# A change to a kernel

A Trainium2 kernel in raw Bass. Each change is traced through the code before it is run; then its result is given, and at the end why.

## The inputs

From the reference program:

~~~python
D_MODEL = 1024
BATCH = 1
SEQ = 1024
DEPTH = 1
GLA_HEADS = 4
GLA_DK = 64
GLA_DV = 128
GLA_QK_DIM = GLA_HEADS * GLA_DK
GLA_V_DIM = GLA_HEADS * GLA_DV
GATE_RANK = 16
GATE_NORMALIZER = 16.0
CHUNK = 64
CONV_DIM = 512
CONV_WIDTH = 3
IN_SPLITS = (GLA_QK_DIM, GLA_QK_DIM, GLA_V_DIM, GLA_V_DIM, GATE_RANK, CONV_DIM, CONV_DIM, CONV_DIM)
IN_DIM = sum(IN_SPLITS)
MIX_DIM = GLA_V_DIM + CONV_DIM
FFN_HIDDEN = int(math.ceil(8 * D_MODEL / 3 / 256) * 256)
PLE_DIM = 256
NORM_EPS = 1e-6
D_MIX = D_MODEL
HEAD_DIM = 64
W_A = D_MIX // 4
W_B = D_MIX // 4
W_C = D_MIX - W_A - W_B
N_HEADS_A = W_A // HEAD_DIM
N_Q_HEADS = W_C // HEAD_DIM
GQA_GROUP = 4
N_KV_HEADS = N_Q_HEADS // GQA_GROUP
KV_W = N_KV_HEADS * HEAD_DIM
CHUNK_2 = 128
CONV_WIDTH_2 = 31
CONV_PAD = CONV_WIDTH_2 // 2
WINDOW = 128
BLOCK = 128
N_BUCKETS = 32
MAX_DISTANCE = 128
LN_EPS = 1e-5
NEG_INF = -1e30
DEEPNORM_ALPHA = (2 * DEPTH) ** 0.25
DEEPNORM_BETA = (8 * DEPTH) ** -0.25
def setup_inputs(seed=0):
    out = dict(first_inputs(seed))
    for name, value in second_inputs(seed + 1).items():
        if name != "x":
            out[name + "_2"] = value
    return out
def setup_inputs(seed=0):
    import zlib
    import numpy as np
    out = dict(_drawn_inputs(seed))
    spreads = {}
    factors = {'b_gate': 3.565,
     'gn_g': 3.135,
     'ln3_g': 8.0,
     'ln_in_b_2': 2.77,
     'gmlp_ln_g_2': 8.0,
     'gmlp_ln_b_2': 51.005,
     'b_spatial_2': 6.169,
     'conv_b_2': 8.0,
     'conv_ln_g_2': 8.0,
     'conv_ln_b_2': 39.028,
     'attn_sink_2': 64.0,
     'rel_bias_2': 5.439,
     'post_ln_b_2': 2.737}
    for name, (base, spread) in spreads.items():
        noise = np.random.default_rng([zlib.crc32(name.encode()), seed]).standard_normal(out[name].shape)
        drawn = base * np.exp(spread * noise) if base else spread * noise
        out[name] = __import__('jax').numpy.asarray(drawn.astype(out[name].dtype))
    for name, factor in factors.items():
        out[name] = (out[name] * factor).astype(out[name].dtype)
    return out
~~~

## The kernel

This version passes the check below. Parts that the changes do not touch are left out, as marked.

~~~python
import math
from contextlib import ExitStack
import concourse.bass as bass
from concourse import mybir
import numpy as np
F32 = mybir.dt.float32
F32R = mybir.dt.float32r
I32 = mybir.dt.int32
ALU = mybir.AluOpType
ACT = mybir.ActivationFunctionType
AX_X = mybir.AxisListType.X
P = 128
T = 1024
HT = 512
D = 1024
KT = D // P
SLOT = KT * P
GLA_H, DK, DV = 4, 64, 128
QK_TILES = GLA_H * DK // P
NCH = T // P
LEVELS = 7
GROUPS1 = 3
RANK = 16
# ... lines 24 to 32 left out
BAND = 3 * P
# ... lines 34 to 62 left out
PARTS = KT - 1
class Tick:
    def __init__(self, eng, sem):
        self.eng, self.sem, self.base, self.k, self.i, self.per = eng, sem, 0, 0, None, 0
    def enter(self, i, per, start=0):
        self.base, self.k, self.i, self.per, self.start = self.base + self.k - start * per, 0, i, per, start
# ... lines 69 to 78 left out
    def wait(self, value=None):
        self.eng.wait_ge(self.sem, self.now() if value is None else value)
def build(nc, x_t, p_t, weights, vec, w_gate_up, consts, masks, onehot, window, rel_bias, w_sp, rows, b_sp, bias_scratch,
          out):
    with ExitStack() as ctx:
        def sem(name):
            return ctx.enter_context(nc.semaphore(name))
# ... lines 86 to 88 left out
        def at(name, kb, shape, dt=F32):
# ... lines 90 to 95 left out
        R = at("R", 184, [P, T])
        sq = at("sq", 188, [P, 2, T])
        acc = at("acc", 196, [P, T])
        C0 = 200
        ident = at("ident", C0, [P, P])
        ones = at("ones", C0 + 0.5, [P, P])
# ... lines 102 to 116 left out
        E = at("E", 104, [P, LEVELS + 2, QK_TILES, P])
# ... lines 118 to 124 left out
        on = at("on", 198, [P, GLA_H, DV])
# ... lines 126 to 134 left out
        acc2 = at("acc2", 120, [P, T])
        mean = at("mean", 124, [P, T])
# ... lines 137 to 141 left out
        acc3, mean2 = at("acc3", 32, [P, T]), at("mean2", 36, [P, T])
# ... lines 143 to 152 left out
        bias = [at("bias0", 8, [P, 4, BAND]), at("bias1", 24, [P, 4, BAND])]
# ... lines 154 to 170 left out
        G = [ctx.enter_context(nc.psum_tensor(f"G{i}", [P, T], F32)) for i in range(2)]
        U = ctx.enter_context(nc.psum_tensor("U", [P, 4, HT], F32))
        U01 = U[:, 0:2, :].rearrange("p a n -> p (a n)")
        U23 = U[:, 2:4, :].rearrange("p a n -> p (a n)")
        S_bank = [U[:, 0, :], U[:, 1, :], G[1][:, 0:HT], G[1][:, HT:T]]
        vec_in, const_in, const2_in, bias_in, x_back, p_in, stored, fvec_out = map(
            sem, ("vec_in", "const_in", "const2_in", "bias_in", "x_back", "p_in", "stored", "fvec_out"))
        x_in = [sem(f"x_in{k}") for k in range(KT)]
        w_in = [sem(f"w_in{u}") for u in range(2)]
        w_hi_done, w_split, w_used = map(sem, ("w_hi_done", "w_split", "w_used"))
        acc_done = sem("acc_done")
        acc_free = [sem(f"acc_free{u}") for u in range(2)]
        op_hi, op_lo = sem("op_hi"), sem("op_lo")
        sq_done, sum_done = sem("sq_done"), sem("sum_done")
        stat_done, root_done, norm_done = map(sem, ("stat_done", "root_done", "norm_done"))
        act_tick, dve_tick = sem("act_tick"), sem("dve_tick")
        f_done, fv_done, ones_done, low_done = map(sem, ("f_done", "fv_done", "ones_done", "low_done"))
        logit_done, sp_done, la_done, cum_done, vtr_done, V_done, sg_done = map(
            sem, ("logit_done", "sp_done", "la_done", "cum_done", "vtr_done", "V_done", "sg_done"))
        D_done, E_done, K_done, kdt_done, kdT_done, lvl_done, lvl_used = map(
            sem, ("D_done", "E_done", "K_done", "kdt_done", "kdT_done", "lvl_done", "lvl_used"))
        o_done, kv_done, st_done, rt_done, on_done, ot_done, out_free, cu_done, tap_done = map(
# ... lines 193 to 198 stand in the diff
            sem, ("yb_done", "avt_done", "avtok_done", "bag_done", "vrt_done", "vn_done", "mixa_done", "ua_done",
                  "cvt_done", "Vt_done"))
        csum_done, cstat, cmean, cd_done, csq, crt, cn_done, csilu, cs_done = map(
            sem, ("csum_done", "cstat", "cmean", "cd_done", "csq", "crt", "cn_done", "csilu", "cs_done"))
        k0_done, k_hi_done, q_hi_done = map(sem, ("k0_done", "k_hi_done", "q_hi_done"))
        k_lo_done = [sem(f"k_lo_done{g}") for g in range(2)]
        qs_done, s_done, sb_done, nm_done, p_done, es_done, pt_done, pT_done, pv_done, oN_done, oT_done, yc_done = map(
            sem, ("qs_done", "s_done", "sb_done", "nm_done", "p_done", "es_done", "pt_done", "pT_done", "pv_done",
                  "oN_done", "oT_done", "yc_done"))
# ... lines 208 to 213 stand in the diff
            return range(3 * grp, min(3 * grp + 3, LEVELS + 1))
        def col(name, j=0):
            return vecs[:, bass.ds(VEC[name] + j, 1)]
        def f(ap):
            return ap.bitcast(F32)
# ... lines 219 to 221 left out
        def _(sp):
# ... lines 223 to 230 left out
            small = [(ones, consts[:, P:2 * P]), (oneh, onehot), (relb, rel_bias), (win, window), (ident, consts[:, 0:P]),
                     (tri, consts[:, 2 * P:3 * P]), (wgu, w_gate_up)]
            for dst, src in small:
                sp.dma_start(dst[:, :], src).then_inc(const_in, 16)
# ... lines 235 to 247 left out
        def keys_lo(eng, g):
            own, other = rows_of(g)
            eng.wait_ge(k_hi_done, 2 * g + 2)
            eng.tensor_tensor(k_lo[g][own, :], ck[own, :], f(k_hi[g][own, :]), ALU.subtract).then_inc(k_lo_done[g], 1)
            eng.wait_ge(k_lo_done[g], 1)
            eng.tensor_tensor(k_lo[g][other, :], ck[own, :], f(k_hi[g][own, :]), ALU.subtract).then_inc(k_lo_done[g], 1)
        @block.gpsimd
        def _(pool):
            def split(u, s, dst, wait=True):
                pool.wait_ge(w_in[u], s * 8 + (16 if u == 0 else 8))
                if wait:
# ... lines 259 to 261 left out
                pool.tensor_scalar(hi, raw[:, u, :], 1.0, None, ALU.mult).then_inc(w_hi_done, 1)
                pool.wait_ge(w_hi_done, s + 1)
                pool.tensor_tensor(lo, raw[:, u, :], f(hi), ALU.subtract).then_inc(w_split, 1)
            bufs = [(w_hi[:, u, :], w_lo[:, u, :]) for u in range(2)]
            split(0, 0, bufs[0], wait=False)
            split(1, 1, bufs[1], wait=False)
# ... lines 268 to 270 left out
            def subtract_mean(n, m):
                pool.wait_ge(mean_done, n)
                for k in range(KT // 2, KT):
                    pool.tensor_tensor(h[:, k, :], h[:, k, :], m[:, :], ALU.subtract).then_inc(cen_done, 1)
            subtract_mean(2, mean)
            split(0, S_IN2 + 1, bufs[0])
            split(1, S_IN2 + 2, (w3_hi[:, :], w3_lo[:, :]), wait=False)
# ... lines 278 to 304 left out
        def _(pe):
            def three(u, c, n, g, hi, lo, k, start, stop, first=False, last=None):
                wh, wl = (w[:, c * P:(c + 1) * P] for w in ((w_hi[:, u, :], w_lo[:, u, :]) if u < 2 else (w3_hi, w3_lo)))
                for w, x, s0, s1 in ((wh, hi, start, False), (wh, lo, False, False), (wl, hi, False, stop)):
                    for b in range(2):
                        mm = pe.matmul(G[g][:, b * HT:(b + 1) * HT], w, x[:, k, b * HT:(b + 1) * HT], start=s0, stop=s1)
                        if first:
                            mm.then_inc(w_used, 1)
                            first = False
                if last is not None:
                    mm.then_inc(last, 1)
            def gemm(u, s, a, g, hi, lo, op=None, free=True, before=None):
# ... lines 317 to 319 left out
                for k in range(KT):
# ... lines 321 to 324 left out
                    three(u, k, KT, g, hi, lo, k, k == 0, k == KT - 1,
                          first=(k == 0 and not (isinstance(s, int) and s == 0)),
# ... lines 327 to 335 left out
            def sums(dst, src, what=stat_done, start=True, stop=True, used=False):
                for b in range(2):
                    mm = pe.matmul(dst[:, b * HT:(b + 1) * HT], ones[:, :], src[:, b * HT:(b + 1) * HT],
                                   start=start, stop=stop)
                    if used and b == 0:
                        mm.then_inc(w_used, 1)
                if stop:
                    mm.then_inc(what, 1)
# ... lines 344 to 354 left out
            for c in range(NCH):
                mm = pe.matmul(U[:, c // 2, c % 2 * 256:c % 2 * 256 + 256], glT[0:RANK + 1, c * P:(c + 1) * P], wgu[:, :],
                               start=True, stop=True)
            mm.then_inc(logit_done, 1)
            def turn_v(j):
                pe.wait_ge(acc_free[1], j + S_VG // 2 + 1)
                for c in range(NCH):
                    mm = pe.transpose(U01[:, c * P:(c + 1) * P], vT[:, c * P:(c + 1) * P], ident[:, :])
# ... lines 363 to 365 left out
            for j in range(QK_TILES):
                for c in range(NCH):
                    mm = pe.matmul(U[:, 2 * j + c // 4, c % 4 * P:(c % 4 + 1) * P], la[:, c, j * P:(j + 1) * P], tri[:, :],
# ... lines 369 to 381 left out
            with pe.Fori(0, 2) as i:
# ... lines 383 to 392 left out
                def scores(m, grp):
# ... lines 394 to 397 left out
                    if grp == GROUPS1 - 1:
                        pe.wait_ge(st_done, c + 1)
                        for j in range(QK_TILES):
                            mm = pe.transpose(U[:, 3, j * P:(j + 1) * P], E[:, LEVELS, j, :], ident[:, :])
                        mm.then_inc(kdt_done, 1)
                    pe.wait_ge(lvl_used, GROUPS1 * c + grp + 1)
                    for l in levels(grp):
                        at_col = l % 3 * P
                        if l < LEVELS:
                            for j in range(QK_TILES):
                                mm = pe.matmul(U[:, j, at_col:at_col + P], E[:, l, j, :], qt[:, l, j, :, :].rearrange("p r n -> p (r n)"),
                                          start=True, stop=True)
                            continue
                        for hd in range(GLA_H):
                            r, j = slice(64 * (hd % 2), 64 * (hd % 2) + 64), hd // 2
                            mm = pe.matmul(U[:, hd % 2, at_col + j * P:at_col + (j + 1) * P], kc[r, j, :], qc[r, j, :], start=True, stop=True)
                    mm.then_inc(lvl_done, 1)
                def outputs(m):
# ... lines 416 to 419 left out
                    for j in range(QK_TILES):
                        pe.matmul(U[:, 2, j * 2 * DV:(j + 1) * 2 * DV], qh[:, m % 2, j, :], state[:, j, :],
                                  start=True, stop=False)
                        for r in range(2):
                            hd = 2 * j + r
                            vv = V[:, bass.ds(c, 1), hd * DV:(hd + 1) * DV].rearrange("p a n -> p (a n)")
                            mm = pe.matmul(U[:, 2, hd * DV:(hd + 1) * DV], Ssb[:, m % 2, r, j, :], vv, start=False, stop=(r == 1))
                    mm.then_inc(o_done, 1)
                    for j in range(QK_TILES):
                        vv = V[:, bass.ds(c, 1), j * 2 * DV:(j + 1) * 2 * DV].rearrange("p a n -> p (a n)")
                        mm = pe.matmul(U[:, 3, j * 2 * DV:(j + 1) * 2 * DV], kdT[:, j, :], vv, start=True, stop=True)
                    mm.then_inc(kv_done, 1)
                def turn_o(m):
                    pe.wait_ge(on_done, 4 * i + m + 1)
                    for hd in range(GLA_H):
                        mm = pe.transpose(U[:, 2, hd * P:(hd + 1) * P], on[:, hd, :], ident[:, :])
                    mm.then_inc(ot_done, 1)
# ... lines 437 to 446 left out
            for n, k in enumerate(order):
                pe.wait_ge(op_lo, KT + n + 1)
                three(1, k, KT, 1, B_hi, B_lo, k, n == 0, n == KT - 1, first=(n == 0),
# ... lines 450 to 454 left out
            def up(s, a, first=False):
                for n in range(4):
                    u = (n + 1) % 2
                    gemm(u, s + n, a + (n + 1) // 2, u, A_hi, A_lo, op=2 * KT if first and n == 0 else None)
                    if first and n == 0:
                        pe.wait_ge(sum_done, 2 * KT)
                        sums(U01, acc)
# ... lines 462 to 465 left out
            up(S_FFN, C_FFN // 2, first=True)
# ... lines 467 to 475 left out
            pe.wait_ge(sum_done, 3 * KT)
            sums(U01, acc)
            gemm4(0, S_PROJ + 1, C_PROJ // 2 + 2, 1, p_hi, p_lo, 0)
            gemm(1, S_PLE, C_PLE // 2, 1, A_hi, A_lo, op=3 * KT)
            gemm(0, S_PLE + 1, C_PLE // 2 + 1, 0, A_hi, A_lo)
# ... lines 481 to 499 stand in the diff
            a2 = C_IN2 // 2
            for k in range(KT):
                for u in (1, 0):
                    if k == 0:
                        pe.wait_ge(w_split, S_IN2 + 2 - u)
                        pe.wait_ge(acc_free[u], a2 + 1 - u)
                    pe.wait_ge(op_lo, 4 * KT + k + 1)
                    three(u, k, KT, u, B_hi, B_lo, k, k == 0, k == KT - 1, first=(k == KT - 1 and u == 0),
# ... lines 508 to 516 left out
            for j in range(2):
                for c in range(NBLK):
                    mm = pe.transpose((U01, U23)[j][:, c * P:(c + 1) * P], avT[:, j, c * P:(c + 1) * P], ident[:, :])
            mm.then_inc(avt_done, 1)
# ... lines 521 to 523 left out
            sums(U01, t1, cstat)
# ... lines 525 to 527 left out
            sums(U23, t1, cstat)
# ... lines 529 to 531 left out
            for c in range(NBLK):
                mm = pe.transpose(U01[:, c * P:(c + 1) * P], cvT[:, c * P:(c + 1) * P], ident[:, :])
            mm.then_inc(cvt_done, 1)
# ... lines 535 to 538 left out
            for j in range(2):
                if j == 0:
                    dst = U23
                else:
                    dst = U01
                    pe.wait_ge(Vt_done, 1)
                for c in range(NBLK):
                    for r in range(2):
                        hd = 2 * j + r
                        mm = pe.matmul(dst[64 * r:64 * r + 64, c * P:(c + 1) * P], vn[:, c, hd * HD:(hd + 1) * HD],
                                       wsp[:, hd, :], start=True, stop=True)
                mm.then_inc(mixa_done, 1)
# ... lines 551 to 564 left out
            def turn_weights(n, par, hd, nkb):
# ... lines 566 to 569 left out
                for kb in range(nkb):
                    mm = pe.transpose(G[0][:, hd % 2 * HT + kb * P:hd % 2 * HT + (kb + 1) * P],
                                      sS[:, par, hd, kb * P:(kb + 1) * P], ident[:, :])
                mm.then_inc(pt_done, 1)
            def values(n, par, hd, nkb, kb0):
# ... lines 575 to 578 left out
                for kb in range(nkb):
                    vv = Vt[:, bass.ds(kb0 + kb, 1), (hd // 4) * HD:(hd // 4) * HD + HD].rearrange("p a n -> p (a n)")
                    mm = pe.matmul(U[:, 2 + par, c0:c0 + HD], pT[:, hd % 2, kb, :], vv, start=(kb == 0), stop=(kb == nkb - 1))
                mm.then_inc(pv_done, 1)
            def turn_att(n, par):
                pe.wait_ge(oN_done, n + 1)
                for j in range(4):
                    mm = pe.transpose(U[:, 2 + par, j * P:(j + 1) * P], oN[:, j * P:(j + 1) * P], ident[:, :])
                mm.then_inc(oT_done, 1)
# ... lines 588 to 608 left out
                weigh(2 * i + 1, 1, 3, 2 * i, BAND), weigh(2 * i + 2, 0, 3, 2 * i + 1, BAND)
            weigh(5, 1, 3, 4, 2 * P), weigh(6, 0, 3, 5), weigh(7, 1, 2, 6), turn_att(7, 1)
            gemm(1, S_OUT2, C_OUT2 // 2, 1, B_hi, B_lo, op=5 * KT)
            gemm(0, S_OUT2 + 1, C_OUT2 // 2 + 1, 0, B_hi, B_lo)
            gemm(1, S_OUT2 + 2, C_OUT2 // 2 + 1, 1, B_hi, B_lo, before=lambda: shift_sum(PARTS + 1, acc3))
            gemm(0, S_OUT2 + 3, C_OUT2 // 2 + 2, 0, B_hi, B_lo)
# ... lines 615 to 621 stand in the diff
            def squares(src, u, last_wait, scale=1.0):
                act.wait_ge(sum_done, last_wait)
                act.nop(nofuse=True)
                act.activation(sq[:, u, :], src, ACT.Square, scale=scale).then_inc(sq_done, 1)
            act.wait_ge(vec_in, 16)
            for k in range(KT):
                act.wait_ge(x_in[k], 16)
                act.activation(A_hi[:, k, :], h[:, k, :], ACT.Copy, scale=col("ln1", k)).then_inc(op_hi, 1)
# ... lines 630 to 634 left out
            def root(n, src, scale, eps, dst=R, at_stat=None):
                act.wait_ge(stat_done, at_stat)
                act.activation(dst[:, :], src, ACT.Sqrt, bias=col(eps), scale=scale).then_inc(root_done, 1)
            root(1, U01, 1.0 / D, "eps", at_stat=1)
# ... lines 639 to 641 left out
            act.dma_start(bias_scratch, fvec[:, :].unsqueeze(1).broadcast_to([HEADS2, P, 512])).then_inc(fvec_out, 16)
            act.wait_ge(fvec_out, 16)
            logits = U[:, :, :].rearrange("p a n -> p (a n)")
# ... lines 645 to 647 left out
            tick.wait()
            tick(act.activation(sp_flat, sp_flat, ACT.Exp, scale=-1.0))
            tick.wait()
            act.activation(sp_flat, sp_flat, ACT.Ln, bias=col("one")).then_inc(sp_done, 1)
# ... lines 652 to 655 left out
            def values(j):
                act.wait_ge(vtr_done, j + 1)
                act.nop(nofuse=True)
                act.activation(V[:, :, bass.ds(j * DV, DV)], U01.rearrange("p (c n) -> p c n", c=NCH), ACT.Copy).then_inc(V_done, 1)
# ... lines 660 to 666 left out
            with act.Fori(0, 2) as i:
                tick.enter(i, 4 * 5)
                def decays(m):
# ... lines 670 to 672 left out
                    for dst, src in ((kc, kT), (qc, qT)):
                        act.activation(dst[:, :, :], src[:, :, bass.ds(c * P, P)], ACT.Copy)
# ... lines 675 to 678 left out
                def turned(m):
                    act.wait_ge(kdt_done, 4 * i + m + 1)
                    act.activation(kdT[:, :, :].rearrange("p j n -> p (j n)"), U[:, 3, 0:QK_TILES * P], ACT.Copy).then_inc(kdT_done, 1)
                def rms(m):
                    act.wait_ge(o_done, 4 * i + m + 1)
                    for hd in range(GLA_H):
                        tick.wait()
                        tick(act.activation(osq[:, :], U[:, 2, hd * DV:(hd + 1) * DV], ACT.Square, accum_out=ms[:, hd:hd + 1]))
                    tick.wait()
                    act.activation(rs[:, :], ms[:, :], ACT.Sqrt, bias=col("eps"), scale=1.0 / DV).then_inc(rt_done, 1)
                def first_tap(jj):
                    act.wait_ge(cu_done, 2 * i + jj + 1)
                    act.nop(nofuse=True)
                    act.activation(tile(y, 2 * i + jj), cu[:, :], ACT.Copy, scale=col("conv", 2 * i + jj + 2 * 4)).then_inc(tap_done, 1)
# ... lines 693 to 699 left out
            for k in (4, 5, 6, 7, 0, 1, 2, 3):
# ... lines 701 to 704 left out
                src = y[:, k - 4, :] if k >= 4 else sgo[:, k, :]
                act.activation(B_hi[:, k, :], src, ACT.Copy).then_inc(op_hi, 1)
# ... lines 707 to 711 left out
            with act.Fori(0, 4) as i:
                for u in range(2):
                    act.wait_ge(acc_free[1 - u], i + (C_OUT + u) // 2 + 1)
                    act.nop(nofuse=True)
                    act.activation(tile(A_hi, 2 * i + u), tile(h, 2 * i + u), ACT.Copy, scale=col("ln2", 2 * i + u)).then_inc(op_hi, 1)
                    squares(tile(h, 2 * i + u), u, 2 * i + KT + u - 1)
            root(2, U01, 1.0 / D, "eps", at_stat=2)
# ... lines 719 to 733 left out
            with act.Fori(0, 4) as i:
                for u in range(2):
                    act.wait_ge(acc_free[1 - u], i + (C_PROJ - 8 + u) // 2 + 1)
                    act.nop(nofuse=True)
                    act.activation(tile(A_hi, 2 * i + u), tile(h, 2 * i + u), ACT.Copy, scale=col("ln3", 2 * i + u)).then_inc(op_hi, 1)
# ... lines 739 to 746 left out
            root(3, U01, 1.0 / D, "eps", at_stat=3)
# ... lines 748 to 752 left out
            def token_mean(n, dst, features):
                act.wait_ge(stat_done, n)
                act.activation(dst[:, :], U01, ACT.Copy, scale=1.0 / features).then_inc(mean_done, 1)
# ... lines 756 to 760 left out
            token_mean(4, mean, 2 * P)
# ... lines 762 to 764 left out
            with act.Fori(1, 4) as i:
                for u in range(2):
                    k, e = 2 * i + u, 4 * i + 2 * u + E3
                    sigmoid(k, i, u)
                    squares(tile(h, k), 0, e - 1, rms)
                    act.wait_ge(d_done, k + 1)
# ... lines 771 to 777 stand in the diff
                act.activation(tile(h, k), tile(h, k), ACT.Identity, bias=col("lnin_b", k), scale=col("lnin_g", k)).then_inc(x2_done, 1)
                act.wait_ge(x2_done, k + 1)
                act.nop(nofuse=True)
                act.activation(tile(B_hi, k), tile(h, k), ACT.Copy).then_inc(op_hi, 1)
            def read(n, dst, func, scale=1.0):
                g = (n + 1) % 2
# ... lines 784 to 801 left out
            for j in range(2):
                act.activation(vn[:, :, j * P:(j + 1) * P], (U01, U23)[j].rearrange("p (c n) -> p c n", c=NBLK), ACT.Copy).then_inc(avtok_done, 1)
# ... lines 804 to 806 left out
            act.activation(vrs[:, :], bag[:, :, 1:2].rearrange("p c n -> p (c n)"), ACT.Sqrt, bias=col("ln_eps")).then_inc(vrt_done, 1)
            act.wait_ge(cstat, 1)
            act.activation(t1[:, :], U01, ACT.Copy, scale=1.0 / CH2).then_inc(cmean, 1)
# ... lines 810 to 817 left out
            act.activation(t2[:, :], U23, ACT.Sqrt, bias=col("ln_eps"), scale=1.0 / CH2).then_inc(crt, 1)
            read(18, cg[:, 0, :], ACT.Silu)
            read(19, cg[:, 1, :], ACT.Silu)
            for j in range(2):
                act.wait_ge(cn_done, j + 1)
                act.activation(co[:, j, :], co[:, j, :], ACT.Silu, bias=col("cln_b", j), scale=col("cln_g", j)).then_inc(csilu, 1)
            act.wait_ge(cvt_done, 1)
            act.activation(Vt[:, :, :].rearrange("p c n -> p (c n)"), U01, ACT.Copy).then_inc(Vt_done, 1)
# ... lines 826 to 829 left out
            for g in range(2):
                act.dma_start(bias[g][:, :, :], bias_view[:, 4 * g:4 * g + 4, :]).then_inc(bias_in, 16)
# ... lines 832 to 837 left out
            def exps(n, par, hd, width):
# ... lines 839 to 841 left out
                act.activation(s, s, ACT.Exp, bias=nm[:, par, hd:hd + 1], accum_out=den[:, par, hd:hd + 1]).then_inc(p_done, 1)
# ... lines 843 to 863 left out
            for k in range(KT):
                src = ua[:, k, :] if k < 2 else co[:, k - 2, :] if k < 4 else cg[:, k - 4, :]
                act.activation(B_hi[:, k, :], src, ACT.Copy).then_inc(op_hi, 1)
            token_mean(7, mean2, 2 * P)
            for k in range(2):
                act.wait_ge(d_done, KT + k + 1)
                squares(h[:, k, :], k, 5 * KT + k - 1)
            with act.Fori(1, 4) as i:
                for u in range(2):
                    act.wait_ge(d_done, 2 * i + KT + u + 1)
# ... lines 874 to 880 stand in the diff
                act.activation(tile(h, k), tile(h, k), ACT.Identity, bias=col("post_b", k), scale=col("post_g", k)).then_inc(fin_done, 1)
        @block.vector
        def _(dve):
            tick = Tick(dve, dve_tick)
            def read_out(a, g, dst):
                dve.wait_ge(acc_done, a + 1)
                dve.tensor_tensor(dst, G[g][:, :], R[:, :], ALU.mult).then_inc(acc_free[g], 1)
            def inverse(n, dst=R):
                dve.wait_ge(root_done, n)
                dve.reciprocal(dst[:, :], dst[:, :]).then_inc(norm_done, 1)
            def clear(t):
                tick(dve.memset(t, 0.0))
                tick.wait()
            def add_square(u, e, e_sq):
                dve.wait_ge(sq_done, e_sq + 1)
                dve.wait_ge(sum_done, e)
                dve.tensor_tensor(acc[:, :], acc[:, :], sq[:, u, :], ALU.add).then_inc(sum_done, 1)
            def low(dst_hi, dst_lo, k_hi, k_lo, src, n, gain=None, done=None):
                dve.wait_ge(op_hi, n + 1)
                if gain is None:
                    ins = dve.tensor_tensor(tile(dst_lo, k_lo), src, f(tile(dst_hi, k_hi)), ALU.subtract)
                else:
                    ins = dve.scalar_tensor_tensor(tile(dst_lo, k_lo), src, gain, f(tile(dst_hi, k_hi)), ALU.mult, ALU.subtract)
                ins.then_inc(op_lo, 1)
            dve.memset(glT[0:RANK + 1, :], 1.0).then_inc(ones_done, 1)
            clear(acc[:, :])
            dve.wait_ge(vec_in, 16)
            for k in range(KT):
                low(A_hi, A_lo, k, k, h[:, k, :], k, col("ln1", k))
# ... lines 910 to 913 left out
            dve.tensor_tensor(fvec[:, :], U[0:HEADS2, 2, :], win[:, :], ALU.add).then_inc(fv_done, 1)
            inverse(1)
            tick.wait()
            dve.wait_ge(norm_done, 1)
            dve.wait_ge(acc_free[0], 1)
            dve.tensor_tensor(glT[0:RANK, :], glT[0:RANK, :], R[0:RANK, :], ALU.mult).then_inc(low_done, 1)
            dve.wait_ge(acc_free[1], 1)
            tick(dve.tensor_tensor(kT[:, 0, :], kT[:, 0, :], R[:, :], ALU.mult))
            read_out(S_KQ + 1, 0, kT[:, 1, :])
            for j in range(QK_TILES):
                s = S_KQ + QK_TILES + j
                dve.wait_ge(acc_done, s + 1)
                dve.scalar_tensor_tensor(qT[:, j, :], G[s % 2][:, :], DK ** -0.5, R[:, :], ALU.mult, ALU.mult).then_inc(acc_free[s % 2], 1)
            dve.wait_ge(sp_done, 1)
            dve.scalar_tensor_tensor(la[:, :, :].rearrange("p a n -> p (a n)"), U[:, :, :].rearrange("p a n -> p (a n)"), 0.0,
                                     sp_t[:, :, :].rearrange("p a n -> p (a n)"), ALU.min, ALU.subtract).then_inc(la_done, 1)
# ... lines 930 to 940 left out
            tick.wait()
            dve.memset(Ssb[:, :, :, :, :], 0.0).then_inc(lvl_used, 1)
            dve.memset(state[:, :, :], 0.0).then_inc(st_done, 1)
            with dve.Fori(0, 2) as i:
# ... lines 945 to 979 left out
                def collect(m, grp):
# ... lines 981 to 983 left out
                    for l in levels(grp):
                        src = U[:, 0:2, l % 3 * P:l % 3 * P + (P if l < LEVELS else QK_TILES * P)]
                        if l < LEVELS:
                            hw = 64 >> l
                            dst = Ssb[:, m % 2, :, :, :].rearrange("p r j (b two n) -> p r j b two n", two=2, n=hw)[:, :, :, :, 1, :]
                            src = src.rearrange("p j (r b n) -> p r j b n", r=2, n=hw)
                            mask = lmask[:, l, :].rearrange("p (b n) -> p b n", n=hw).unsqueeze(1).unsqueeze(1)
                            mask = mask.broadcast_to([P, 2, QK_TILES, 64 // hw, hw])
                        else:
                            dst, src = Ssb[:, m % 2, :, :, :], src.rearrange("p r (j n) -> p r j n", j=QK_TILES)
# ... lines 994 to 1040 left out
                def conv_out(jj):
# ... lines 1042 to 1044 left out
                    dve.tensor_tensor(yj, yj, G[1 - n % 2][:, :], ALU.mult).then_inc(acc_free[1 - n % 2], 1)
# ... lines 1046 to 1060 left out
            clear(acc[:, :])
            dve.wait_ge(x_back, 16)
            with dve.Fori(0, 4) as i:
                for u in range(2):
# ... lines 1065 to 1068 left out
                    low(A_hi, A_lo, k, k, tile(h, k), 2 * KT + k, col("ln2", k))
                    add_square(u, KT + k, KT + k)
            inverse(2)
            dve.wait_ge(norm_done, 2)
# ... lines 1073 to 1075 left out
            def hidden(n, half, kk, buf):
                dve.wait_ge(sa_done, n + kk + 1)
                dve.wait_ge(acc_free[0], half + kk + 2)
                dve.tensor_tensor(ft[:, kk, 1, :], ft[:, kk, 1, :], ft[:, kk, 0, :], ALU.mult).then_inc(hid_done, 1)
                dve.wait_ge(hid_hi, n + kk + 1)
                dve.tensor_tensor(B_lo[:, 2 * buf + kk, :], ft[:, kk, 1, :], f(B_hi[:, 2 * buf + kk, :]), ALU.subtract).then_inc(hid_lo, 1)
# ... lines 1082 to 1087 left out
            for k in range(2):
                dve.wait_ge(p_hi_done, k + 1)
                dve.tensor_tensor(p_lo[:, k, :], p_raw[:, k, :], f(p_hi[:, k, :]), ALU.subtract).then_inc(p_lo_done, 1)
# ... lines 1091 to 1095 left out
            clear(acc[:, :])
# ... lines 1097 to 1104 left out
            with dve.Fori(0, KT) as k:
                low(A_hi, A_lo, k, k, tile(h, k), 3 * KT + k, col("ln3", k))
            def gate_in(k, i, u):
                dve.wait_ge(sg2_done, k + 1)
                tick(dve.tensor_tensor(gs[:, u, :], gs[:, u, :], tile(pj[u], i), ALU.mult))
                tick.wait()
                dve.tensor_tensor(tile(h, k), tile(h, k), gs[:, u, :], ALU.add).then_inc(h_done, 1)
                dve.wait_ge(h_done, k + 1)
            def centre(k):
# ... lines 1114 to 1128 stand in the diff
            inverse(3)
            clear(acc[:, :])
            dve.wait_ge(norm_done, 3)
            for k in range(2):
                read_out(C_PLE + k, 1 - k, gs[:, k, :])
                gate_in(k, 0, k)
                if k == 0:
                    tick(dve.tensor_scalar(acc2[:, :], h[:, 0, :], col("lnf", 0), None, ALU.mult))
                    tick.wait()
                else:
                    dve.scalar_tensor_tensor(acc2[:, :], h[:, 1, :], col("lnf", 1), acc2[:, :], ALU.mult, ALU.add).then_inc(part_done, 1)
                add_square(k, E3 + k, E3 + k)
            dve.wait_ge(mean_done, 1)
            for k in range(2):
                centre(k)
            unshift(acc2, mean)
            for k in range(2):
                add_square(k, E3 + 2 + k, E3 + 2 + k)
            def next_tile(k, i, u, e, before=True):
                read_out(C_PLE + k, 1 - u, gs[:, u, :])
                if before:
                    dve.wait_ge(d_done, k)
                    dve.wait_ge(part_done, k - 1)
                    dve.tensor_tensor(acc2[:, :], acc2[:, :], tile(h, k - 1), ALU.add).then_inc(part_done, 1)
# ... lines 1153 to 1158 left out
            next_tile(2, 1, 0, E3 + 4, before=False), next_tile(3, 1, 1, E3 + 6)
            with dve.Fori(2, 3) as i:
                tick.enter(i, 2, start=2)
                for u in range(2):
                    next_tile(2 * i + u, i, u, 4 * i + 2 * u + E3)
# ... lines 1164 to 1173 stand in the diff
                    if k:
                        after(k - 1)
                    if k < KT // 2 - 1:
                        less_mean(k + 1, m)
                        tick.wait()
            def low2(k):
                low(B_hi, B_lo, k, k, tile(h, k), 4 * KT + k)
            scaled_half(mean, low2)
# ... lines 1182 to 1187 left out
            for j in range(2):
                projected(2 * j), projected(2 * j + 1)
                dve.tensor_tensor(yb[:, j, :], yb[:, j, :], t1[:, :], ALU.mult).then_inc(yb_done, 1)
            dve.wait_ge(yb_done, 2)
            mid = TAPS2 // 2
            for tap in [mid] + [t for t in range(TAPS2) if t != mid]:
                last = tick.now()
                for j in range(2):
                    w, o = col("conv2", tap * 2 + j), tap - mid
                    if o == 0:
                        tick(dve.tensor_scalar(co[:, j, :], yb[:, j, :], w, col("conv2_b", j), ALU.mult, ALU.add))
                        continue
                    lo, hi = max(0, -o), T - max(0, o)
                    tick.wait(last - 1 + j)
                    tick(dve.scalar_tensor_tensor(co[:, j, lo:hi], yb[:, j, lo + o:hi + o], w, co[:, j, lo:hi], ALU.mult, ALU.add))
            projected(9), projected(10)
            tick(dve.tensor_tensor(ua[:, 0, :], ua[:, 0, :], t2[:, :], ALU.mult))
            projected(11)
            tick(dve.tensor_tensor(ua[:, 1, :], ua[:, 1, :], t1[:, :], ALU.mult))
            tick.wait()
# ... lines 1208 to 1212 left out
            tick.wait()
# ... lines 1214 to 1217 left out
            tick(dve.reciprocal(vrs[:, :], vrs[:, :]))
            tick.wait()
            for c in range(NBLK):
                tick(dve.tensor_scalar(vn[:, c, :], vn[:, c, :], bag[:, c, 0:1], vrs[:, c:c + 1], ALU.subtract, ALU.mult))
            tick.wait()
            gain, shift = (row_t[:, s:s + CH2].unsqueeze(1).broadcast_to([P, NBLK, CH2]) for s in (0, CH2))
            tick(dve.tensor_tensor(vn[:, :, :], vn[:, :, :], gain, ALU.mult))
            tick.wait()
            dve.tensor_tensor(vn[:, :, :], vn[:, :, :], shift, ALU.add).then_inc(vn_done, 1)
            dve.wait_ge(cmean, 1)
            for j in range(2):
                dve.tensor_tensor(co[:, j, :], co[:, j, :], t1[:, :], ALU.subtract).then_inc(cd_done, 1)
# ... lines 1230 to 1233 left out
            tick.wait()
            for j in range(2):
                dve.tensor_tensor(co[:, j, :], co[:, j, :], t2[:, :], ALU.mult).then_inc(cn_done, 1)
            projected(4), projected(5)
            for j in range(2):
                dve.wait_ge(csilu, j + 1)
                dve.tensor_tensor(co[:, j, :], co[:, j, :], bgs[:, j, :], ALU.mult).then_inc(cs_done, 1)
# ... lines 1241 to 1281 left out
            def divided(n, par):
# ... lines 1283 to 1287 left out
                dve.tensor_tensor(oN[:, :].rearrange(heads, j=4, half=2), U[:, 2 + par, :].rearrange(heads, j=4, half=2),
                                  over, ALU.mult).then_inc(oN_done, 1)
            def gate(n, par):
                dve.wait_ge(oT_done, n + 1)
                g = cg[:, :, bass.ds(n * P, P)]
                dve.tensor_tensor(g, g, U[:, 2 + par, :].rearrange("p (j n) -> p j n", j=4), ALU.mult).then_inc(yc_done, 1)
# ... lines 1294 to 1323 left out
            for k in range(KT):
                src = ua[:, k, :] if k < 2 else co[:, k - 2, :] if k < 4 else cg[:, k - 4, :]
                low(B_hi, B_lo, k, k, src, 5 * KT + k)
            dve.wait_ge(op_lo, 6 * KT)
            clear(acc[:, :])
            dve.wait_ge(x2_done, KT)
            def summed(k, i, u):
                dve.wait_ge(acc_done, C_OUT2 + k + 1)
                dve.scalar_tensor_tensor(tile(h, k), tile(h, k), ALPHA, G[1 - u][:, :], ALU.mult, ALU.add).then_inc(acc_free[1 - u], 1)
                dve.wait_ge(acc_free[1 - u], i + (C_OUT2 + u) // 2 + 1)
            def centre2(k):
                dve.tensor_tensor(tile(h, k), tile(h, k), mean2[:, :], ALU.subtract).then_inc(d_done, 1)
            def sum_in(k, u):
                if not (isinstance(k, int) and k == KT - 1):
                    dve.wait_ge(d_done, k + KT + 1)
                    dve.wait_ge(part_done, k + PARTS)
                    dve.tensor_tensor(acc3[:, :], acc3[:, :], tile(h, k), ALU.add).then_inc(part_done, 1)
                add_square(u, k + 5 * KT, k + 5 * KT)
            summed(0, 0, 0), summed(1, 0, 1)
            dve.tensor_tensor(acc3[:, :], h[:, 0, :], h[:, 1, :], ALU.add).then_inc(part_done, 1)
            dve.wait_ge(mean_done, 3)
            for k in range(2):
                centre2(k)
            dve.wait_ge(part_done, PARTS + 1)
            unshift(acc3, mean2)
            for k in range(2):
                add_square(k, 5 * KT + k, 5 * KT + k)
            with dve.Fori(1, 3) as i:
                for u in range(2):
                    k = 2 * i + u
                    summed(k, i, u), centre2(k), sum_in(k, u)
# ... lines 1355 to 1362 stand in the diff
                scaled(k)
def kernel(**inputs):
    import concourse.bacc as bacc
    from concourse.bass_utils import run_bass_kernel_spmd
    a = {name: np.asarray(v, dtype=None) for name, v in inputs.items()}
    def feature_major(x, n):
# ... lines 1369 to 1375 left out
    slots = [slot(np.concatenate([lr, np.zeros((D, P - RANK), w1.dtype)], axis=1))]
# ... lines 1377 to 1408 left out
    vec = np.concatenate([
# ... lines 1410 to 1413 left out
        np.full((P, 1), EPS, f32), np.full((P, 1), LN_EPS, f32), np.full((P, 1), LN_EPS * EPS, f32), np.ones((P, 1), f32)], axis=1)
    assert vec.shape == (P, NVEC)
    pos = np.arange(P)
    consts = np.concatenate([np.eye(P, dtype=f32), np.ones((P, P), f32),
                             np.triu(np.ones((P, P), f32)) / f32.type(16)], axis=1)
# ... lines 1419 to 1451 left out
~~~

## The check

Each version is built for the chip and then run in the instruction-level simulator with its race detector on. The run must end, and the outputs must be finite and agree with the reference within bounds. A version can fail by a data race, a semaphore race, a deadlock, NaN or inf, wrong values, a read of memory that it has not written, or a refusal by the build. The simulator fills memory that was never written with NaN and refuses most reads of bytes that still belong to an earlier tile.

## Change 1, to the kernel above

~~~diff
--- before.py
+++ after.py
@@ -193,6 +193,7 @@
             sem, ("o_done", "kv_done", "st_done", "rt_done", "on_done", "ot_done", "out_free", "cu_done", "tap_done"))
         sa_done, hid_done, hid_hi, hid_lo, p_hi_done, p_lo_done, sg2_done, h_done = map(
             sem, ("sa_done", "hid_done", "hid_hi", "hid_lo", "p_hi_done", "p_lo_done", "sg2_done", "h_done"))
+        rows_done = sem("rows_done")
         part_done, mean_done, d_done, cen_done, var_done, n_done, x2_done = map(
             sem, ("part_done", "mean_done", "d_done", "cen_done", "var_done", "n_done", "x2_done"))
         yb_done, avt_done, avtok_done, bag_done, vrt_done, vn_done, mixa_done, ua_done, cvt_done, Vt_done = map(
@@ -208,6 +209,9 @@
         fin_done = sem("fin_done")
         def tile(t, j):
             return t[:, bass.ds(j, 1), :].rearrange("p a n -> p (a n)")
+        QT, QP = T // 4, P // 4
+        var_q, msq_q, inv_q = (R[:, i * QT:(i + 1) * QT] for i in range(3))
+        quarters = [(slice(g * QP, (g + 1) * QP), slice(g * QT, (g + 1) * QT)) for g in range(4)]
         def rows_of(g):
             return slice(HD * g, HD * g + HD), slice(HD - HD * g, P - HD * g)
         def levels(grp):
@@ -481,19 +485,27 @@
             def shift_sum(n, src):
                 pe.wait_ge(part_done, n)
                 sums(U01, src)
-            def last_sums(src, n_part, n_d, n_sum, used=False):
+            def last_sums(src, n_part, n_d, n_sum, n_mean, n_norm, used=False):
                 pe.wait_ge(part_done, n_part)
                 sums(U01, src, stop=False, used=used)
                 pe.wait_ge(d_done, n_d)
                 sums(U01, h[:, KT - 1, :], start=False)
                 pe.wait_ge(sum_done, n_sum)
-                sums(U23, acc)
+                for parts, tokens in quarters:
+                    mm = pe.matmul(U[parts, 2, 0:QT], ones[:, 0:QP], acc[:, tokens], start=True, stop=True)
+                mm.then_inc(stat_done, 1)
+                pe.wait_ge(mean_done, n_mean)
+                pe.wait_ge(norm_done, n_norm)
+                for parts, tokens in quarters:
+                    row = slice(parts.start, parts.start + 1)
+                    mm = pe.matmul(U01[:, tokens], ones[row, :], inv_q[row, :], start=True, stop=True)
+                mm.then_inc(rows_done, 1)
             gemm(1, S_PLE + 2, C_PLE // 2 + 1, 1, A_hi, A_lo, before=lambda: shift_sum(1, acc2))
             gemm(0, S_PLE + 3, C_PLE // 2 + 2, 0, A_hi, A_lo)
             with pe.Fori(2, 4) as i:
                 gemm(1, 2 * i + S_PLE, i + C_PLE // 2, 1, A_hi, A_lo)
                 gemm(0, 2 * i + S_PLE + 1, i + C_PLE // 2 + 1, 0, A_hi, A_lo)
-            last_sums(acc2, PARTS, KT, 5 * KT, used=True)
+            last_sums(acc2, PARTS, KT, 5 * KT, 2, 4, used=True)
             def pair(s, a, op=None):
                 gemm(1, s, a, 1, B_hi, B_lo, op=op)
                 gemm(0, s + 1, a + 1, 0, B_hi, B_lo)
@@ -615,7 +627,7 @@
             with pe.Fori(2, 4) as i:
                 gemm(1, 2 * i + S_OUT2, i + C_OUT2 // 2, 1, B_hi, B_lo)
                 gemm(0, 2 * i + S_OUT2 + 1, i + C_OUT2 // 2 + 1, 0, B_hi, B_lo)
-            last_sums(acc3, 2 * PARTS, 2 * KT, 6 * KT)
+            last_sums(acc3, 2 * PARTS, 2 * KT, 6 * KT, 4, 5)
         @block.scalar
         def _(act):
             tick = Tick(act, act_tick)
@@ -771,7 +783,7 @@
                     squares(tile(h, k), 1, e)
             token_mean(5, mean, D)
             act.wait_ge(var_done, 1)
-            act.activation(R[:, :], R[:, :], ACT.Sqrt, bias=col("ln_rms_eps")).then_inc(root_done, 1)
+            act.activation(var_q, var_q, ACT.Sqrt, bias=col("ln_rms_eps")).then_inc(root_done, 1)
             with act.Fori(0, KT) as k:
                 act.wait_ge(n_done, k + 1)
                 act.nop(nofuse=True)
@@ -874,7 +886,7 @@
                     squares(tile(h, 2 * i + u), u, 2 * i + 5 * KT + u - 1)
             token_mean(8, mean2, D)
             act.wait_ge(var_done, 2)
-            act.activation(R[:, :], R[:, :], ACT.Sqrt, bias=col("ln_eps")).then_inc(root_done, 1)
+            act.activation(var_q, var_q, ACT.Sqrt, bias=col("ln_eps")).then_inc(root_done, 1)
             with act.Fori(0, KT) as k:
                 act.wait_ge(n_done, k + KT + 1)
                 act.nop(nofuse=True)
@@ -1114,15 +1126,17 @@
                 dve.scalar_tensor_tensor(tile(h, k), tile(h, k), col("lnf", k), mean[:, :], ALU.mult, ALU.subtract).then_inc(d_done, 1)
             def unshift(total, shift):
                 dve.scalar_tensor_tensor(total[:, :], shift[:, :], -2.0, total[:, :], ALU.mult, ALU.add).then_inc(part_done, 1)
-            def factor(n_mean, n_stat, n_root, m, free):
+            def factor(n_mean, n_stat, n_root, m, n_rows):
                 dve.wait_ge(mean_done, n_mean)
-                tick(dve.tensor_tensor(free[:, :], m[:, :], m[:, :], ALU.mult))
+                for parts, tokens in quarters:
+                    tick(dve.tensor_tensor(msq_q[parts, :], m[parts, tokens], m[parts, tokens], ALU.mult))
                 dve.wait_ge(stat_done, n_stat)
                 tick.wait()
-                dve.scalar_tensor_tensor(R[:, :], U23, 1.0 / D, free[:, :], ALU.mult, ALU.subtract).then_inc(var_done, 1)
+                dve.scalar_tensor_tensor(var_q, U[:, 2, 0:QT], 1.0 / D, msq_q, ALU.mult, ALU.subtract).then_inc(var_done, 1)
                 less_mean(0, m)
-                inverse(n_root)
-                tick.wait()
+                dve.wait_ge(root_done, n_root)
+                dve.reciprocal(inv_q, var_q).then_inc(norm_done, 1)
+                dve.wait_ge(rows_done, n_rows)
             def less_mean(k, m):
                 tick(dve.tensor_tensor(h[:, k, :], h[:, k, :], m[:, :], ALU.subtract))
             E3 = 3 * KT
@@ -1164,10 +1178,9 @@
                 tick.leave(1)
             next_tile(6, 3, 0, E3 + 12), next_tile(7, 3, 1, E3 + 14)
             add_square(1, E3 + 15, E3 + 15)
-            factor(2, 6, 4, mean, acc2)
-            dve.wait_ge(norm_done, 4)
+            factor(2, 6, 4, mean, 1)
             def scaled(k):
-                dve.tensor_tensor(tile(h, k), tile(h, k), R[:, :], ALU.mult).then_inc(n_done, 1)
+                dve.tensor_tensor(tile(h, k), tile(h, k), U01, ALU.mult).then_inc(n_done, 1)
             def scaled_half(m, after):
                 for k in range(KT // 2):
                     scaled(k)
@@ -1355,8 +1368,7 @@
             for u in range(2):
                 k = KT - 2 + u
                 summed(k, 3, u), centre2(k), sum_in(k, u)
-            factor(4, 9, 5, mean2, acc3)
-            dve.wait_ge(norm_done, 5)
+            factor(4, 9, 5, mean2, 2)
             scaled_half(mean2, lambda k: None)
             dve.wait_ge(cen_done, KT)
             with dve.Fori(KT // 2, KT) as k:
~~~

### Trace

1. The hunks in order.
 - Semaphores: `rows_done` is added.
 - Views: `var_q`, `msq_q`, `inv_q` are columns 0:256, 256:512 and 512:768 of `R`. `quarters` pairs partitions 32g..32g+31 with tokens 256g..256g+255.
 - PE `last_sums`: four M=32 matmuls into `U[parts, 2, 0:QT]` replace `sums(U23, acc)`. After waits on `mean_done` and `norm_done`, four K=1 matmuls write `U01[:, tokens]` and increment `rows_done`.
 - PE callers pass (2, 4) and (4, 5).
 - ACT: both square roots shrink from `R` to `var_q`.
 - DVE `factor`: four squares into `msq_q`, the variance into `var_q`, a reciprocal into `inv_q`, then a wait on `rows_done`. A `tick.wait()` goes.
 - DVE `scaled`: the second operand is `U01` instead of `R`. Both waits on `norm_done` after `factor` go.

2. Space and names. `R` is [P, 1024] fp32, so the three views end at column 768 and fit. No allocation is made, and one semaphore is added. `last_sums`, `factor` and `scaled` are called after all these names exist.

3. Is the statistics matmul legal and right? `ones[:, 0:QP]` has 128 rows and 32 columns; `acc[:, tokens]` has 256 columns. The output partitions start at 0, 32, 64, 96, which are column tile positions. All four write bank 2, but in four quadrants. The Trainium skill's PSUM page lets different column tiles access one bank at once in disjoint partitions, and a start clears bits only in the quadrants written. After it, partition p of group g holds the sum over features of tokens 256g..256g+255. The increment on the last matmul suffices, because matmuls complete in program order.

4. Do the `stat_done` numbers hold? `root` uses 1, 2 and 3, `token_mean(4, ...)` uses 4, and the U01 total gives 5. The quarter sums give one increment, to 6, as `sums(U23, acc)` did. The second use gives 7, 8 and 9. `factor(2, 6, 4, mean, 1)` and `factor(4, 9, 5, mean2, 2)` agree.

5. DVE arithmetic. `msq_q[parts, :]` takes `m[parts, tokens]` twice, on the same partitions, both inputs in one quadrant. `mean` comes from an all-ones matmul, so each partition holds every token's mean. All 128 partitions of `msq_q` are written before `tick.wait()`, which now covers four increments. The variance reads one PSUM input and one SBUF input, which is legal. ACT takes the root in place after `var_done`; the reciprocal waits on `root_done`. Columns 768:1024 keep old data that nothing new reads.

6. Does the early write of `msq_q` overrun a reader of `R`? The printed readers of `R` in this phase are `read_out` calls on the same DVE. The last, for tile 7, is followed by `gate_in`, which waits on `h_done` before the chain that leads to `mean_done` 2. The write is therefore likely late enough.

7. The removed `tick.wait()` protected `h[:, 0, :]`: `less_mean(0, m)` writes it and `scaled(0)` reads it. Between them now stand the reciprocal and `dve.wait_ge(rows_done, n_rows)`. VectorE is a strict FIFO, and the skill's VectorE page records that one intervening DVE operation removes the stale read. The wait also needs the reciprocal's completion through `norm_done`, then PE. That gap looks covered, though less directly than by the old tick. The removed `norm_done` wait is replaced on PE before `inv_q` is read, and DVE no longer reads the reciprocal.

8. Does PE write U01 before ACT has read the mean out? `pe.wait_ge(mean_done, n_mean)` stands before the row matmuls. `token_mean(4, ...)` is the first increment and `token_mean(5, ...)` the second, so 2 means the copy is finished; `token_mean(7, ...)` and `token_mean(8, ...)` give 3 and 4. `inverse(1..3)` account for `norm_done` 1 to 3, the new reciprocals for 4 and 5. There is no cycle: PE waits for ACT and DVE, DVE's reciprocal does not wait for rows, and `stat_done` 6 was issued earlier.

9. Does a later PE write overrun `scaled`'s reads of U01? After the first use PE runs GEMMs into `G`, each contracting all eight `B` tiles. Those need `op_lo` for each tile, after `x2_done` and `n_done`. The next printed write of U01 transposes `avT`, whose source is such a GEMM's result (that source and its wait are in left-out lines). In the second use no printed PE write follows. DVE reads U01 only after `rows_done`.

10. The row matmuls themselves: `ones[row, :]` and `inv_q[row, :]` with rows 0, 32, 64, 96. Both operands start on the same partition, a legal row tile start. By value, 1.0 × inv is broadcast to 128 partitions, so the number is right. The outputs:
 - g=0: row tile 0, columns 0:256, bank 0.
 - g=1: row tile 32, columns 256:512, bank 0.
 - g=2: row tile 64, columns 512:768, bank 1.
 - g=3: row tile 96, columns 768:1024, bank 1.

11. May g=0 and g=1 run together? They use different row groups, and the skill's TensorE page says that such matmuls run concurrently, starting about 4 ns apart. Both write all four quadrants of bank 0, in different columns. The skill's PSUM page says different row tiles may not access one bank at the same time, that software must synchronise them, and that this raises `PSUM_COLLISION` even from TensorE alone; four or more fp32 columns suffice. Here each writes 256 columns. Nothing stands between them: the loop has no wait, and the only increment is after g=3. In-order completion does not separate overlapping writes. g=2 and g=3 repeat this in bank 1.

12. Does the earlier code do this anywhere printed? In `scores`, heads on partitions 0..63 and 64..127 write `U[:, hd % 2, ...]`: row tile 0 to bank 0, row tile 64 to bank 1. That keeps each row tile in its own bank. The `mixa_done` matmuls have K=128 and differ by column tile only. The printed code thus holds no precedent for two row tiles of one tiling mode in one bank.

13. Weighing. Counts, values, buffer reuse and the removed tick close. The remaining fault is the pair of row tiles 0 and 32 in bank 0, then 64 and 96 in bank 1, with no ordering. It is met at the first `last_sums`. The doubt is whether the check models overlap of row tiles within TensorE; if not, the values would be right and the version would pass. The forecast is a PSUM bank conflict.

Verdict before the run: it fails with a data race (chance of passing: 36 in 100).

### Result

The version failed with a data race.

~~~text
PsumBankConflict: PSUM bank conflict (core 0): PE WRITE(U) and the earlier PE WRITE(U) both use PSUM bank 4, partitions 0-31, and nothing orders them: the earlier instruction is PE instruction #5562 and engine PE is only synchronized with PE instructions through #5561. PSUM collision: two Tensor Engine matmuls from different row tiles (stationary operands at SBUF partitions 0 and 32, tiling mode 32x128) write the same PSUM bank quadrant (partitions 0-127 and 0-127) without ordering. The PE array runs different row tiles of one tiling mode concurrently; on trn2 this is NRT error 1004 (PSUM_COLLISION) at 4 or more fp32 columns per matmul and silently wrong sums at 1-2 columns.
Prior Instruction I-3321 :  PE Matmult wait:S[norm_done]>=4 out=[dt.float32@U_set:[[2048, 128], [1, 256]]] in=[dt.float32@R_57_set+512:[[1024, 1], [1, 256]], dt.float32@ones_61_set:[[128, 1], [1, 128]]] start_tensor_calc=True stop_tensor_calc=True tile_size=(32, 128) tile_position=(0, 0) 
Current Instruction I-3322 :  PE Matmult out=[dt.float32@U_set+256:[[2048, 128], [1, 256]]] in=[dt.float32@R_57_set+33280:[[1024, 1], [1, 256]], dt.float32@ones_61_set+4096:[[128, 1], [1, 128]]] start_tensor_calc=True stop_tensor_calc=True tile_size=(32, 128) tile_position=(32, 0) 
~~~

## Trying a fix

Step 11 found it: I-3321 is g=0 (partition 0, `norm_done` 4), I-3322 is g=1 (partition 32, offset 256). PSUM bank 4 is `U`'s bank 0. Each row matmul must complete before the next; bank 1 and the second `last_sums` need this too.

~~~diff
--- before.py
+++ after.py
@@ -499,6 +499,6 @@
                 for parts, tokens in quarters:
                     row = slice(parts.start, parts.start + 1)
-                    mm = pe.matmul(U01[:, tokens], ones[row, :], inv_q[row, :], start=True, stop=True)
-                mm.then_inc(rows_done, 1)
+                    pe.matmul(U01[:, tokens], ones[row, :], inv_q[row, :], start=True, stop=True).then_inc(rows_done, 1)
+                    pe.wait_ge(rows_done, 4 * (n_norm - 4) + parts.start // QP + 1)
             gemm(1, S_PLE + 2, C_PLE // 2 + 1, 1, A_hi, A_lo, before=lambda: shift_sum(1, acc2))
             gemm(0, S_PLE + 3, C_PLE // 2 + 2, 0, A_hi, A_lo)
@@ -1137,5 +1137,5 @@
                 dve.wait_ge(root_done, n_root)
                 dve.reciprocal(inv_q, var_q).then_inc(norm_done, 1)
-                dve.wait_ge(rows_done, n_rows)
+                dve.wait_ge(rows_done, 4 * n_rows)
             def less_mean(k, m):
                 tick(dve.tensor_tensor(h[:, k, :], h[:, k, :], m[:, :], ALU.subtract))
~~~

Each row matmul now increments `rows_done`, and PE waits for that count before issuing the next. The counts are 1 to 4 with `n_norm` 4 and 5 to 8 with `n_norm` 5; DVE waits for 4 and 8. PE waits only for its own issued matmuls, so no cycle arises. The remaining risk is a hidden fault behind the first: the removed tick before `scaled(0)`, or a reuse of `U01` in left-out lines. Both look ordered. Chance of passing: 86 in 100.

The patched version passed the check.

The run confirms the ordering and the counts 1 to 4 and 5 to 8; the patched version was not run on a chip. The patch cures the fault but orders more than needed. "Each row matmul must complete before the next" is false of g=1 and g=2, which write different banks, and the wait after g=3 precedes no row matmul. The patch gives up the overlap across banks. No run tested its waits one by one.

## Why change 1 failed

The rule that decides the case is in the message and the Trainium skill's PSUM page: different row tiles of one tiling mode must not write one bank and quadrant unordered, and disjoint columns do not help. Before the change, `sums` contracted over all 128 partitions of `ones`, so it used one row tile, and `scaled` read `R` with no row matmul at all.

A chip would fail too: the skill page gives error 1004 for two such writes at four or more columns, and these have 256.

The trace in hindsight. The forecast before the first run was right, for the right cause. Step 11 decided it, on the row and column list of step 10; both hold. The result settles step 13's doubt whether the check models row tiles within TensorE. The patched version, which also lacks the `tick.wait()` that change 1 removed, shows that step 7's gap passes the check. Steps 6 and 9 rested partly on left-out lines; the pass bears both out for the check.

To carry over. When a change slices matmul operands to a few partitions at different 32-partition starts, list each matmul's row tile and output bank; two row tiles of one tiling mode that write one bank and quadrant without ordering can collide even in disjoint columns.
